# Transformer layer: two kinds of attention and a routed mixture of experts

A Trainium2 kernel in raw Bass, and a series of changes to it. Each change is traced through the code, then its result is given.

The kernel runs one layer on 256 tokens: projections, two kinds of attention, an output projection, routing to the top 4 of 32 experts, and the expert network. Each engine has its own program in one block, and semaphores order them, through step counters such as `pe_steps` and `dve_steps` and through load and use counters such as `gu_loaded` and `gu_used`. Experts are processed two per turn in slots of 64 tokens: turn 0 is written out, a hardware loop covers the middle turns, and `last_pair` handles the final turn. SP streams expert weights into the double buffers `GU` and `DN`, refilling rows once `gu_used` or `dn_used` shows that the matmuls have read them. Expert outputs are scattered by matmul into the PSUM banks `y_acc`, copied to `y_out` and stored.

## The inputs

The reference program's inputs, by name, type and shape:

~~~text
x: float32 [1, 256, 1024]
attn_norm_g: float32 [1, 1024]
w_in: float32 [1, 1024, 2112]
a_q_norm_g: float32 [1, 64]
a_k_norm_g: float32 [1, 64]
rel_bias: float32 [32, 8]
q_a_norm_g: float32 [1, 256]
w_q_b: float32 [1, 256, 768]
kv_a_norm_g: float32 [1, 256]
w_kv_b: float32 [1, 256, 1024]
b_q_norm_g: float32 [1, 192]
b_k_norm_g: float32 [1, 192]
w_out: float32 [1, 1024, 1024]
ffn_norm_g: float32 [1, 1024]
router_w: float32 [1, 1024, 32]
router_b: float32 [1, 32]
w_gate_up: float32 [1, 32, 1024, 2048]
b_gate_up: float32 [1, 32, 2048]
w_down: float32 [1, 32, 1024, 1024]
b_down: float32 [1, 32, 1024]
~~~

## The kernel

This version passes the check below. Parts that the changes do not touch are left out, as marked.

~~~python
from contextlib import ExitStack
import numpy as np
import concourse.bass as bass
from concourse import mybir
F32 = mybir.dt.float32
BF16 = mybir.dt.bfloat16
I32 = mybir.dt.int32
ALU = mybir.AluOpType
ACT = mybir.ActivationFunctionType
AX = mybir.AxisListType.X
P = 128
SEQ, D = 256, 1024
TT = SEQ // P
KD = D // P
HALF = 512
A_HEADS, A_DIM, A_WIDTH = 8, 64, 512
B_HEADS, NOPE, ROPE, V_DIM = 4, 128, 64, 128
QK_DIM = NOPE + ROPE
LORA = 256
C_COL = 3 * A_WIDTH
KPE_COL = C_COL + 2 * LORA
IN_W = KPE_COL + ROPE
EXPERTS, TOP_K, FF = 32, 4, 1024
LIMIT, ALPHA = 7.0, 1.702
EPS = 1e-6
BUCKETS, MAX_DIST = 32, 2048
NEG = -1e30
LOW = -3e38
SLOT = 64
MAX_MORE = 16
MORE = MAX_MORE + 2
SLOTS = EXPERTS + MORE
GAIN_DMAS = 9
NCHUNK, DCHUNK = 4, 2
def constants():
    eye = np.eye(P, dtype=np.float32)
    iota = np.tile(np.arange(1, 65, dtype=np.float32), (P, 1))
# ... lines 38 to 47 left out
    slot_expert = np.tile(np.arange(EXPERTS, dtype=np.float32), (P, 1))
    eye3 = np.tile(np.eye(EXPERTS, dtype=np.float32), (4, 1))
# ... lines 50 to 58 left out
    c_rel = np.concatenate([onehot, np.tile(lnc, (BUCKETS, 1))], 1)
    return np.ascontiguousarray(c_all, np.float32), np.ascontiguousarray(c_rel, np.float32)
C_SMALL = P + 64 + EXPERTS
C_ALL_W = C_SMALL + 2 * P + TT * ROPE * 2 + 128 + 2 * P + 1 + EXPERTS
class Steps:
    def __init__(self, sem, names):
        self.sem, self.names, self.next = sem, list(names), 0
        assert len(set(self.names)) == len(self.names)
    def at(self, name):
        return self.names.index(name) + 1
    def done(self, name, instruction):
        assert self.names[self.next] == name, (self.names[self.next], name)
        self.next += 1
        instruction.then_inc(self.sem, 1)
def layer_kernel(nc, x, attn_norm_g, w_in, a_q_norm_g, a_k_norm_g, rel_bias, q_a_norm_g, w_q_b, kv_a_norm_g,
                 w_kv_b, b_q_norm_g, b_k_norm_g, w_out, ffn_norm_g, router_w, router_b, w_gate_up, b_gate_up,
                 w_down, b_down, c_all, c_rel, out):
    with ExitStack() as ctx:
        def sb(name, shape, dt=F32):
            return ctx.enter_context(nc.sbuf_tensor(name, shape, dt))
        def sem(name):
            return ctx.enter_context(nc.semaphore(name))
        ring = sb("ring", [P, 2 * KD * 2 * FF])
        dring = sb("dring", [P, 2 * KD * D])
        GU = [ring[:, b * KD * 2 * FF:(b + 1) * KD * 2 * FF].rearrange("p (k n) -> p k n", k=KD) for b in range(2)]
        DN = [dring[:, b * KD * D:(b + 1) * KD * D].rearrange("p (k n) -> p k n", k=KD) for b in range(2)]
# ... lines 85 to 101 left out
        dram_rev = nc.dram_tensor("dram_rev", (A_HEADS, 384), F32)
        dram_bias = nc.dram_tensor("dram_bias", (P, A_HEADS, 384), F32)
        w0 = 0
        def wcut(n):
            nonlocal w0
            w0 += n
            return work[:, w0 - n:w0]
# ... lines 109 to 129 left out
        GROUPS = 4
        GROUP = KD * 2 * FF // GROUPS
        def chunks_of(g, chunks=NCHUNK, groups=GROUPS):
            return range(g * chunks // groups, (g + 1) * chunks // groups)
        def group(t, g):
            return t[:, g * GROUP:(g + 1) * GROUP].rearrange("p (k n) -> p k n", k=KD)
        w_k, w_q, w_v = (group(ring, g) for g in range(3))
        CE_W = IN_W - C_COL
        CE_HALF = CE_W // 2
        w_ce = ring[:, 3 * GROUP:3 * GROUP + KD * CE_W].rearrange("p (k n) -> p k n", k=KD)
        w_out_sb = [group(dring, g) for g in range(2)]
        T = ring[:, KD * 2 * FF:]
        t0 = 0
        def tcut(n):
            nonlocal t0
            t0 += n
            return T[:, t0 - n:t0]
# ... lines 147 to 175 left out
        def scut(n):
            nonlocal s0
            s0 += n
            return st[:, s0 - n:s0]
# ... lines 180 to 194 left out
        def rcut(n):
            nonlocal r0
            r0 += n
            return rt[:, r0 - n:r0]
# ... lines 199 to 203 left out
        R = gu_flat
# ... lines 205 to 215 left out
        PAIR = 2 * SLOT
        y_out = ring[:, 0:2 * D].rearrange("p (t n) -> p t n", t=TT)
        bank = [ctx.enter_context(nc.psum_tensor(f"bank{i}", [P, HALF], F32)) for i in range(8)]
# ... lines 219 to 248 left out
        def bank_of(name):
            return bank[bank_at[job_at[name]]]
        y_acc = [[bank_of(f"oP{t}{h}") for h in range(2)] for t in range(TT)]
        pe_steps, dve_steps, act_steps, pool_steps = sem("pe_steps"), sem("dve_steps"), sem("act_steps"), sem("pool_steps")
        PE = Steps(pe_steps, list(first_done) + [n for n, _, _ in jobs[:-len(tail)] if n not in first_done] + list(tail_done) + ["cnt", "cum", "gateT", "table"])
        ACTS = Steps(act_steps,
# ... lines 255 to 263 left out
        DVE = Steps(dve_steps,
# ... lines 265 to 275 left out
                    + ["hT10", "posr0", "sel00", "oP11", "hT11", "r21", "lg1"]
                    + [f"{n}1" for n in ("max8_", "top", "nm1_", "rep", "mask")]
                    + ["posr1", "sel01", "y_seed11", "cnt", "x1", "x2", "x3"]
                    + [f"{n}{t}" for t in range(2) for n in ("gm", "gden", "grd", "gate")]
                    + ["cum", "td", "tge", "tlt", "tA", "tR", "tE"]
                    + ["table", "pairsum", "turns_fetch", "turns_less",
                       "slots_e", "main_e", "first_m", "first"])
        POOL = Steps(pool_steps,
                     ["half", "px0", "px1"]
                     + [f"{n}{t}" for t in range(2) for n in ("pc", "gk", "kc", "ks1", "ks2", "kadd")]
                     + [f"{n}{t}" for t in range(2) for n in ("gq", "qc", "qs1", "qs2", "qadd", "pq", "pk", "pa")]
                     + ["n00", "n01", "n02", "n10", "n11", "zero_y", "zero_G", "p20", "p21"])
        ld = {n: sem("ld_" + n) for n in ("x0", "x1", "g_attn", "gains", "ident", "const", "wCK0", "wCK1", "wCK2", "wCK4", "wCK6", "wQ", "wV", "lora", "rel", "small", "wout0", "wout1",
                                          "bias_a", "b_gu", "b_dn", "gain_pk")}
        st_rev, st_bias = sem("st_rev"), sem("st_bias")
        st_out = sem("st_out")
        gu_loaded = [[sem(f"gu_loaded{b}{c}") for c in range(NCHUNK)] for b in range(2)]
        dn_loaded = [sem(f"dn_loaded{b}") for b in range(2)]
        gu_used, dn_used = sem("gu_used"), sem("dn_used")
        select_steps, sel_ready, onehot_ready = sem("select_steps"), sem("sel_ready"), sem("onehot_ready")
        xet_done, xet_ready = sem("xet_done"), sem("xet_ready")
        gt_done, gt_ready = sem("gt_done"), sem("gt_ready")
        gate_ready, up_ready, upgate_ready = sem("gate_ready"), sem("up_ready"), sem("upgate_ready")
        sig_ready, h_ready = sem("sig_ready"), sem("h_ready")
        t_done, hT_ready = sem("t_done"), sem("hT_ready")
        y_ready, y_final, out_ready = sem("y_ready"), sem("y_final"), sem("out_ready")
        dn_last, y_last0, y_last1, out_dve = sem("dn_last"), sem("y_last0"), sem("y_last1"), sem("out_dve")
        dn_early = [sem(f"dn_early{n}") for n in range(3)]
        dn_end = [sem(f"dn_end{q}") for q in range(2)]
        SEL_OPS = 4
        def fill(t, c, n=1):
            return t[:, c * (KD // NCHUNK):(c + n) * (KD // NCHUNK), :]
        def gu_dram(e, c, n=1):
            w = w_gate_up[e] if isinstance(e, int) else w_gate_up[bass.ds(e, 1)].rearrange("a d f -> (a d) f")
            return w.rearrange("(p k) f -> p k f", k=KD)[:, c * (KD // NCHUNK):(c + n) * (KD // NCHUNK), :]
        def dn_dram(e, c):
            rows = FF // DCHUNK
            w = w_down[e] if isinstance(e, int) else w_down[bass.ds(e, 1)].rearrange("a d f -> (a d) f")
            return w[c * rows:(c + 1) * rows, :].rearrange("(p k) f -> p k f", p=P)
        def dn_whole(e):
            w = w_down[e] if isinstance(e, int) else w_down[bass.ds(e, 1)].rearrange("a d f -> (a d) f")
            return w.rearrange("(c p k) f -> p c k f", c=DCHUNK, p=P)
        def dn_fill(b, c):
            return DN[b][:, c * (KD // DCHUNK):(c + 1) * (KD // DCHUNK), :]
        SLABS = ((0, 1), (1, 1), (2, 2), (4, 2), (6, 2))
        block = ctx.enter_context(nc.Block())
        @block.sync
        def _(sp):
            w_rows = w_in[0].rearrange("(k p) n -> p k n", p=P)
            w_out_rows = w_out[0].rearrange("(k p) n -> p k n", p=P)
            sp.dma_start(xs[:, 0, :], x[0, 0:P, :]).then_inc(ld["x0"], 16)
            for k, n in SLABS:
                sp.dma_start(w_ce[:, k:k + n], w_rows[:, k:k + n, C_COL:IN_W]).then_inc(ld[f"wCK{k}"], 16)
                if k:
                    sp.dma_start(w_k[:, k:k + n], w_rows[:, k:k + n, 512:1024]).then_inc(ld[f"wCK{k}"], 16)
            sp.dma_start(xs[:, 1, :], x[0, P:SEQ, :]).then_inc(ld["x1"], 16)
            sp.dma_start(iota, c_all[:, P:P + 64]).then_inc(ld["const"], 16)
            sp.dma_start(eye3, c_all[:, P + 64:C_SMALL]).then_inc(ld["const"], 16)
            sp.dma_start(gu_flat[:, 0:C_ALL_W - C_SMALL], c_all[:, C_SMALL:]).then_inc(ld["const"], 16)
            sp.dma_start(wqb, w_q_b[0].rearrange("(k p) n -> p k n", p=P)).then_inc(ld["lora"], 16)
            sp.dma_start(wkvb, w_kv_b[0].rearrange("(k p) n -> p k n", p=P)).then_inc(ld["lora"], 16)
            sp.dma_start(w_q, w_rows[:, :, 0:512]).then_inc(ld["wQ"], 16)
            sp.dma_start(w_v, w_rows[:, :, 1024:1536]).then_inc(ld["wV"], 16)
            for j in range(4):
                sp.dma_start(b_gu[j * EXPERTS:(j + 1) * EXPERTS, :], b_gate_up[0][:, j * HALF:(j + 1) * HALF]).then_inc(ld["b_gu"], 16)
            sp.dma_start(w_out_sb[0], w_out_rows[:, :, 0:HALF]).then_inc(ld["wout0"], 16)
            sp.dma_start(w_out_sb[1], w_out_rows[:, :, HALF:D]).then_inc(ld["wout1"], 16)
            for g, done in ((3, "pE1"), (0, "pK1"), (1, "pQ1")):
                sp.wait_ge(pe_steps, PE.at(done))
                for c in chunks_of(g):
                    sp.dma_start(fill(GU[0], c), gu_dram(0, c)).then_inc(gu_loaded[0][c], 16)
            for g in range(GROUPS):
                if g == 0:
                    sp.wait_ge(dve_steps, DVE.at("max12"))
                if g == 2:
                    sp.wait_ge(pe_steps, PE.at("pV1"))
                    for c in chunks_of(2):
                        sp.dma_start(fill(GU[0], c), gu_dram(0, c)).then_inc(gu_loaded[0][c], 16)
                    sp.wait_ge(pe_steps, PE.at("vB1"))
                for c in chunks_of(g):
                    sp.dma_start(fill(GU[1], c), gu_dram(1, c)).then_inc(gu_loaded[1][c], 16)
            def first_down(b, c, q):
                k = slice(2 * q, 2 * q + 2)
                sp.dma_start(dn_fill(b, c)[:, k, :], dn_dram(b, c)[:, k, :]).then_inc(dn_loaded[b], 16)
# ... lines 360 to 366 left out
            first_down(0, 1, 1)
            first_down(1, 1, 1)
            sp.wait_ge(pe_steps, PE.at("lg1"))
            first_down(1, 0, 0)
            sp.wait_ge(dve_steps, DVE.at("y_seed11"))
            first_down(1, 1, 0)
            def expert(slot):
                if isinstance(slot, int):
                    return slot
                return sp.value_load(slot_e[0:1, bass.ds(slot, 1)], min_val=0, max_val=EXPERTS - 1)
            def fetch_gate_up(i, b):
                e = expert(i * 2 + (b + 2))
                n = 1 if isinstance(i, int) else 2
                for c in range(0, NCHUNK, n):
                    sp.wait_ge(gu_used, i * (2 * NCHUNK) + (b * NCHUNK + c + n))
                    sp.dma_start(fill(GU[b], c, n), gu_dram(e, c, n)).then_inc(gu_loaded[b][c - c % 2], 16)
                return e
            def fetch(i):
                for b in range(2):
                    e = fetch_gate_up(i, b)
                    if isinstance(i, int):
                        for c in range(DCHUNK):
                            sp.wait_ge(dn_used, i * (2 * DCHUNK) + (b * DCHUNK + c + 1))
                            sp.dma_start(dn_fill(b, c), dn_dram(e, c)).then_inc(dn_loaded[b], 16)
                    else:
                        sp.wait_ge(dn_used, i * (2 * DCHUNK) + (b + 1) * DCHUNK)
                        sp.dma_start(DN[b].rearrange("p (c k) n -> p c k n", c=DCHUNK), dn_whole(e)).then_inc(dn_loaded[b], 16)
            def fetch_last(i):
                e = [fetch_gate_up(i, b) for b in range(2)]
                for n, (b, c) in enumerate(((0, 0), (0, 1), (1, 0))):
                    sp.wait_ge(dn_used, i * (2 * DCHUNK) + n + 1)
                    sp.dma_start(dn_fill(b, c), dn_dram(e[b], c)).then_inc(dn_early[n], 16)
                sp.wait_ge(dn_used, i * (2 * DCHUNK) + 2 * DCHUNK)
                for q in range(2):
                    k = 2 * q
                    sp.dma_start(dn_fill(1, 1)[:, k:k + 2, :], dn_dram(e[1], 1)[:, k:k + 2, :]).then_inc(dn_end[q], 16)
            fetch(0)
            sp.wait_ge(dve_steps, DVE.at("turns_less"))
            turns_fetch = sp.value_load(turns[0:1, 1:2], min_val=EXPERTS // 2 - 2, max_val=(EXPERTS + MAX_MORE) // 2 - 2)
            sp.wait_ge(dve_steps, DVE.at("main_e"))
            with sp.Fori(1, turns_fetch) as i:
                fetch(i)
            fetch_last(turns_fetch)
            for t in range(TT):
                for h in range(2):
                    sp.wait_ge(out_ready if h == 0 else out_dve, t + 1)
                    half = slice(h * HALF, (h + 1) * HALF)
                    sp.dma_start(out[0, t * P:(t + 1) * P, half], y_out[:, t, half]).then_inc(st_out, 16)
            sp.wait_ge(st_out, 16 * 2 * TT)
        @block.tensor
        def _(pe):
            def begin(name):
                n = job_at[name]
                last_here = [m for m in range(n) if bank_at[m] == bank_at[n]][-1:]
                for m in last_here:
                    _, engine, step = jobs[m]
                    if engine == "dve":
                        pe.wait_ge(dve_steps, DVE.at(step))
                    else:
                        pe.wait_ge(act_steps, ACTS.at(step))
                return bank_of(name)
            pe.wait_ge(ld["ident"], 16)
            pe.wait_ge(ld["g_attn"], 16)
            b = begin("gA")
            PE.done("gA", nc.tensor.transpose(b[:, 0:8], gr_a, ident[0:8, 0:8]))
# ... lines 432 to 438 left out
            def project(name, t, w, n):
                b = begin(name)
                for k in range(KD):
                    last = nc.tensor.matmul(b[:, 0:n], xT[:, k, t * P:(t + 1) * P], w[:, k, :], start=k == 0, stop=k == KD - 1)
                PE.done(name, last)
# ... lines 444 to 467 left out
            for k0, n in SLABS:
                slab(0, k0, n, banks)
                if k0 == 2:
                    b = begin("rel")
                    pe.wait_ge(ld["rel"], 32)
                    PE.done("rel", nc.tensor.matmul(b[0:A_HEADS, 0:384], rel_sb, rel_tab[:, 0:384], start=True, stop=True))
            turn_in(1)
            banks = {n: begin(n) for n in ("pC1", "pE1", "pK1")}
            for k0, n in SLABS:
                slab(1, k0, n, banks)
                if k0 == 2:
                    pe.wait_ge(ld["gains"], 16 * GAIN_DMAS)
                    b = begin("gB")
                    PE.done("gB", nc.tensor.transpose(b[:, 0:16], gr, ident[0:16, 0:16]))
                if k0 == 4:
                    turn_latent(0)
            pe.wait_ge(ld["lora"], 32)
            latent(0)
            turn_latent(1)
            pe.wait_ge(ld["wQ"], 16)
            project("pQ0", 0, w_q, 512)
            latent(1)
            project("pQ1", 1, w_q, 512)
            pe.wait_ge(ld["wV"], 16)
            project("pV0", 0, w_v, 512)
            def turn(name, blocks):
                b = begin(name)
                for j, src in enumerate(blocks):
                    last = nc.tensor.transpose(b[:, j * P:(j + 1) * P], src, ident)
                PE.done(name, last)
# ... lines 498 to 531 left out
            def value(h, key_tile):
                if h < A_HEADS:
                    return pr[:, key_tile, 1024 + h * A_DIM:1024 + (h + 1) * A_DIM]
                return kvb[:, key_tile, h - A_HEADS, NOPE:NOPE + V_DIM]
# ... lines 536 to 556 left out
            def turned(h, kt):
                o = (h % 2) * 256 + kt * P
                return probT1[h // 2][:, o:o + P]
# ... lines 560 to 584 left out
            def out_part(b, t, g, ks):
                for k in ks:
                    last = nc.tensor.matmul(b[:, :], mixT[:, k, t * P:(t + 1) * P], w_out_sb[g][:, k, :], start=k == 0, stop=k == KD - 1)
                return last
            def turn_x(t, g):
                pe.wait_ge(dve_steps, DVE.at(f"oP{t}{g}"))
                turn(f"hT{t}{g}", [xs[:, t, (4 * g + j) * P:(4 * g + j + 1) * P] for j in range(4)])
            def logits(t, ks, b):
                for k in ks:
                    if k % 4 == 0:
                        pe.wait_ge(dve_steps, DVE.at(f"hT{t}{k // 4}"))
                    last = nc.tensor.matmul(b[:, 0:EXPERTS], h2T[:, k, t * P:(t + 1) * P], w_router[:, k, :], start=k == 0, stop=k == KD - 1)
                return last
# ... lines 598 to 603 left out
            PE.done("oP11a", out_part(b_last, 1, 1, range(0, 4)))
            pe.wait_ge(ld["small"], 32)
            b = begin("lg0")
            PE.done("lg0", logits(0, range(KD), b))
# ... lines 608 to 615 left out
            turn_x(1, 1)
            def gather(blocks=range(KD), tiles=range(TT), zeroed=False):
                for k in blocks:
                    o = (ps_a if k < KD // 2 else ps_b)[:, (k % 4) * PAIR:(k % 4 + 1) * PAIR]
# ... lines 620 to 628 left out
            b = begin("rank1")
            nc.tensor.matmul(b[:, 0:EXPERTS], ones, mask[:, 0, :], start=True, stop=False)
            pe.wait_ge(dve_steps, DVE.at("mask1"))
            PE.done("rank1", nc.tensor.matmul(b[:, 0:EXPERTS], before, mask[:, 1, :], start=False, stop=True))
            pe.wait_ge(dve_steps, DVE.at("sel01"))
            pe.wait_ge(act_steps, ACTS.at("hn1"))
            gather(range(0, 4), (1,), zeroed=True).then_inc(xet_done, 1)
            gather(range(4, KD), (1,), zeroed=True).then_inc(xet_done, 1)
            def scatter():
                for t in range(TT):
                    for h in range(2):
                        nc.tensor.matmul(y_acc[t][h][:, :], GT[:, t * P:(t + 1) * P], y_sb[:, h, :],
                                         start=False, stop=False, skip_group_check=True)
            def add_bias(b):
                for u, ps in enumerate((ps_gate, ps_up)):
                    for h in range(2):
                        rows = slice((2 * u + h) * EXPERTS, (2 * u + h + 1) * EXPERTS)
                        nc.tensor.matmul(ps[64 * h:64 * h + 64, :], onehot[rows, b, :], b_gu[rows, :], start=False, stop=False,
                                         tile_position=(rows.start, 64 * h))
            def gate_up(i, b, pieces):
                for c in pieces:
                    if isinstance(i, int):
                        pe.wait_ge(gu_loaded[b][c], 16)
                    elif c % 2 == 0:
                        pe.wait_ge(gu_loaded[b][c], (i + 2) * 16)
                    pe.wait_ge(xet_ready, i * 2 + (1 if c < NCHUNK // 2 else 2))
                    for k in range(c * KD // NCHUNK, (c + 1) * KD // NCHUNK):
                        for u, ps in enumerate((ps_gate, ps_up)):
                            for h in range(2):
                                last = nc.tensor.matmul(ps[64 * h:64 * h + 64, :], xeT[:, k, b * SLOT:(b + 1) * SLOT],
                                                        GU[b][:, k, u * FF + h * HALF:u * FF + (h + 1) * HALF],
                                                        start=k == 0, stop=k == KD - 1)
                    last.then_inc(gu_used, 1)
            def pair_of_experts(i, first):
                for b in range(2):
                    n = i * 2 + b
                    gate_up(i, b, range(0, 1))
                    if first and b == 0:
                        pe.wait_ge(xet_ready, 2)
                        nc.tensor.matmul(cnt_ps, mask[:, 0, :], ones[:, 0:1], start=True, stop=False)
                        PE.done("cnt", nc.tensor.matmul(cnt_ps, mask[:, 1, :], ones[:, 0:1], start=False, stop=True))
                    gate_up(i, b, range(1, 2))
                    pe.wait_ge(onehot_ready, n + 1)
                    add_bias(b)
                    if first and b == 0:
                        pe.wait_ge(dve_steps, DVE.at("x3"))
                        PE.done("cum", nc.tensor.matmul(cum_ps, before[0:EXPERTS, 0:EXPERTS], extra[0:EXPERTS, :], start=True, stop=True))
                    gate_up(i, b, range(2, 3))
                    if first and b == 0:
                        pe.wait_ge(dve_steps, DVE.at("gate1"))
                        for t in range(TT):
                            last = nc.tensor.transpose(gate_ps[:, t * P:(t + 1) * P], gate[:, t, :], ident)
                        PE.done("gateT", last)
                        pe.wait_ge(dve_steps, DVE.at("tE"))
                        PE.done("table", nc.tensor.matmul(table_ps, ones[0:EXPERTS, :], table_in, start=True, stop=True))
                    gate_up(i, b, range(3, 4))
                    if b == 0:
                        if first:
                            pe.wait_ge(dve_steps, DVE.at("table"))
                            pe.wait_ge(ld["b_dn"], 16)
                        pe.wait_ge(y_ready, n + 1)
                        scatter()
                        pe.wait_ge(sel_ready, i * 2 + 1)
                        for t in range(TT):
                            last = nc.tensor.transpose(ps_b[:, t * P:(t + 1) * P], selG[:, t, :], ident)
                        last.then_inc(gt_done, 1)
                    else:
                        pe.wait_ge(y_ready, n + 1)
                        pe.wait_ge(gt_ready, i + 1)
                        pe.wait_ge(sel_ready, i * 2 + 2)
                        gather(range(0, 4)).then_inc(xet_done, 1)
                        gather(range(4, KD)).then_inc(xet_done, 1)
                    pe.wait_ge(h_ready, n + 1)
                    for c in range(4):
                        last = nc.tensor.transpose(ps_gate[:, c * P:(c + 1) * P], g_sb[:, c * P:(c + 1) * P], ident)
                    last.then_inc(t_done, 1)
                    pe.wait_ge(hT_ready, n + 1)
                    if b == 1:
                        pe.wait_ge(xet_ready, i * 2 + 3)
                    pe.wait_ge(dn_loaded[b], 64 if isinstance(i, int) else (i + 5) * 16)
                    for c in range(DCHUNK):
                        for k in range(4):
                            o = k * P + c * SLOT
                            for h in range(2):
                                last = nc.tensor.matmul(ps_a[64 * h:64 * h + 64, :], hT[:, o:o + SLOT], DN[b][:, c * 4 + k, h * HALF:(h + 1) * HALF],
                                                        start=c == 0 and k == 0, stop=c == DCHUNK - 1 and k == 3)
                        last.then_inc(dn_used, 1)
            cnt_ps, cum_ps, table_ps = ps_b[0:EXPERTS, 0:1], ps_b[0:EXPERTS, 8:9], ps_b[:, 64:64 + 3 * MORE]
            gate_ps = ps_a[0:EXPERTS, 0:SEQ]
            pe.wait_ge(ld["b_gu"], 64)
            def last_pair(i):
                for b in range(2):
                    n = i * 2 + b
                    gate_up(i, b, range(0, 2))
                    pe.wait_ge(onehot_ready, n + 1)
                    add_bias(b)
                    gate_up(i, b, range(2, 4))
                    if b == 0:
                        pe.wait_ge(y_ready, n + 1)
                        scatter()
                        pe.wait_ge(sel_ready, i * 2 + 1)
                        for t in range(TT):
                            last = nc.tensor.transpose(ps_b[:, t * P:(t + 1) * P], selG[:, t, :], ident)
                        last.then_inc(gt_done, 1)
                    if b == 1:
                        down_last(i, 0, 0, ps_a, hT)
                    pe.wait_ge(h_ready, n + 1)
                    for c in range(4):
                        last = nc.tensor.transpose(ps_gate[:, c * P:(c + 1) * P], g_sb[:, c * P:(c + 1) * P], ident)
                    last.then_inc(t_done, 1)
                    if b == 0:
                        pe.wait_ge(hT_ready, n + 1)
                down_last(i, 0, 1, ps_a, hT).then_inc(dn_last, 1)
                pe.wait_ge(gt_ready, i + 1)
                pe.wait_ge(hT_ready, i * 2 + 2)
                down_last(i, 1, 0, ps_b, hT_last)
                down_last(i, 1, 1, ps_b, hT_last).then_inc(dn_last, 1)
            def down_last(i, b, c, ps, h_sb):
                if (b, c) != (1, DCHUNK - 1):
                    pe.wait_ge(dn_early[b * DCHUNK + c], 16)
                for k in range(4):
                    if (b, c) == (1, DCHUNK - 1) and k % 2 == 0:
                        pe.wait_ge(dn_end[k // 2], 16)
                    o = k * P + c * SLOT
                    for h in range(2):
                        last = nc.tensor.matmul(ps[64 * h:64 * h + 64, :], h_sb[:, o:o + SLOT], DN[b][:, c * 4 + k, h * HALF:(h + 1) * HALF],
                                                start=c == 0 and k == 0, stop=c == DCHUNK - 1 and k == 3)
                return last
            pair_of_experts(0, True)
            pe.wait_ge(dve_steps, DVE.at("turns_less"))
            turns_less = pe.value_load(turns[0:1, 0:1], min_val=EXPERTS // 2 - 1, max_val=(EXPERTS + MAX_MORE) // 2 - 1)
            with pe.Fori(1, turns_less) as i:
                pair_of_experts(i, False)
            last_pair(turns_less)
            for h, copied in ((0, y_last0), (1, y_last1)):
                pe.wait_ge(copied, 2)
                for t in range(TT):
                    nc.tensor.matmul(y_acc[t][h][:, :], GT[:, t * P:(t + 1) * P], y_sb[:, h, :],
                                     start=False, stop=True, skip_group_check=True).then_inc(y_final, 1)
        @block.scalar
        def _(act):
            def own(name):
                act.wait_ge(act_steps, ACTS.at(name))
            act.dma_start(ident, c_all[:, 0:P]).then_inc(ld["ident"], 16)
            act.dma_start(gr_a, attn_norm_g[0].rearrange("(k p) -> k p", p=P)).then_inc(ld["g_attn"], 16)
            act.dma_start(w_k[:, 0:1], w_in[0].rearrange("(k p) n -> p k n", p=P)[:, 0:1, 512:1024]).then_inc(ld["wCK0"], 16)
            def square_x(t):
                act.wait_ge(ld[f"x{t}"], 16)
                ACTS.done(f"sqx{t}", nc.scalar.activation(sq[:, 0:D], xs[:, t, :], ACT.Square, scale=float(D) ** -0.5, accum_out=r_x[:, t:t + 1]))
                own(f"sqx{t}")
            square_x(0)
            act.dma_start(rel_tab, c_rel[:, :]).then_inc(ld["rel"], 16)
            act.dma_start(rel_sb, rel_bias[:, :]).then_inc(ld["rel"], 16)
            for at, g, n in ((0, ffn_norm_g, 8), (8, q_a_norm_g, 2), (10, kv_a_norm_g, 2)):
                act.dma_start(gr[at:at + n, :], g[0].rearrange("(k p) -> k p", p=P)).then_inc(ld["gains"], 16)
            for at, g in ((12, a_q_norm_g), (13, a_k_norm_g)):
                act.dma_start(gr[at:at + 1, :].rearrange("p (h n) -> p h n", h=2),
                              g[0:1, :].unsqueeze(1).to_broadcast([1, 2, A_DIM])).then_inc(ld["gains"], 16)
            for at, g in ((14, b_q_norm_g), (15, b_k_norm_g)):
                act.dma_start(gr[at:at + 1, :], g[0:1, 0:NOPE]).then_inc(ld["gains"], 16)
            act.dma_start(gq_rope, b_q_norm_g[0:1, NOPE:QK_DIM].to_broadcast([P, ROPE])).then_inc(ld["gains"], 16)
            act.dma_start(gk_rope, b_k_norm_g[0:1, NOPE:QK_DIM].to_broadcast([P, ROPE])).then_inc(ld["gains"], 16)
            act.dma_start(router_bias[:, :], router_b[0:1, :].to_broadcast([P, EXPERTS])).then_inc(ld["small"], 16)
            act.dma_start(w_router, router_w[0].rearrange("(k p) e -> p k e", p=P)).then_inc(ld["small"], 16)
            act.wait_ge(dve_steps, DVE.at("rel"))
            act.dma_start(dram_rev[:, :], rel_rev).then_inc(st_rev, 16)
            def scaled(name, o, n, r):
                act.wait_ge(pe_steps, PE.at(name))
                ACTS.done(name, nc.scalar.activation(o, bank_of(name)[:, 0:n], ACT.Copy, scale=r))
            def first_parts(t):
                act.wait_ge(pool_steps, POOL.at(f"px{t}"))
                scaled(f"pC{t}", pr[:, t, C_COL:C_COL + CE_HALF], CE_HALF, r_x[:, t:t + 1])
                scaled(f"pE{t}", pr[:, t, C_COL + CE_HALF:IN_W], CE_HALF, r_x[:, t:t + 1])
                scaled(f"pK{t}", pr[:, t, 512:1024], 512, r_x[:, t:t + 1])
# ... lines 803 to 839 left out
            def copied(name, o, i):
                act.wait_ge(pe_steps, PE.at(name))
                ACTS.done(name, nc.scalar.activation(o, i, ACT.Copy))
            def of(name, blocks=4):
                return bank_of(name)[:, 0:blocks * P].rearrange("p (h t) -> p h t", h=blocks)
# ... lines 845 to 851 left out
            def exponentials(t, heads):
                for h in heads:
                    act.wait_ge(dve_steps, DVE.at(f"max{t}{h // 4}"))
                    ACTS.done(f"e{t}{h}", nc.scalar.activation(prob[t][:, h, :], prob[t][:, h, :], ACT.Exp, bias=n_max[:, t, h:h + 1],
                                                               accum_out=den[:, t, h:h + 1]))
# ... lines 857 to 879 left out
            def weights_of(t):
                act.wait_ge(dve_steps, DVE.at(f"nm1_{t}"))
                ACTS.done(f"exp{t}", nc.scalar.activation(ex[:, t, :], lg[:, t, 0:EXPERTS], ACT.Exp, bias=n_m1[:, t:t + 1]))
# ... lines 883 to 891 left out
            act.wait_ge(pool_steps, POOL.at("zero_G"))
            nc.scalar.activation(GT[0:EXPERTS, :], ps_a[0:EXPERTS, 0:SEQ], ACT.Copy).then_inc(y_ready, 1)
            def pair_of_experts(i):
                for b in range(2):
                    n = i * 2 + b
                    act.wait_ge(gate_ready, n + 1)
                    nc.scalar.activation(ps_gate[:, :], g_sb, ACT.Sigmoid, scale=ALPHA).then_inc(sig_ready, 1)
                    act.wait_ge(t_done, n + 1)
                    nc.scalar.activation(hT, ps_gate[:, :], ACT.Copy).then_inc(hT_ready, 1)
                    if b == 0:
                        act.wait_ge(gt_done, i + 1)
                        nc.scalar.activation(GT, ps_b[:, 0:SEQ], ACT.Copy).then_inc(gt_ready, 1)
                    act.wait_ge(dn_used, (n + 1) * DCHUNK)
                    for h in range(2):
                        last = nc.scalar.activation(y_sb[64 * b:64 * b + 64, h, :], ps_a[64 * h:64 * h + 64, :], ACT.Copy)
                    last.then_inc(y_ready, 1)
            def last_pair(i):
                for b, h_sb in ((0, hT), (1, hT_last)):
                    n = i * 2 + b
                    act.wait_ge(gate_ready, n + 1)
                    nc.scalar.activation(ps_gate[:, :], g_sb, ACT.Sigmoid, scale=ALPHA).then_inc(sig_ready, 1)
                    act.wait_ge(t_done, n + 1)
                    nc.scalar.activation(h_sb, ps_gate[:, :], ACT.Copy).then_inc(hT_ready, 1)
                    if b == 0:
                        act.wait_ge(gt_done, i + 1)
                        nc.scalar.activation(GT, ps_b[:, 0:SEQ], ACT.Copy).then_inc(gt_ready, 1)
                for b, ps in enumerate((ps_a, ps_b)):
                    act.wait_ge(dn_last, b + 1)
                    nc.scalar.activation(y_sb[64 * b:64 * b + 64, 0, :], ps[0:64, :], ACT.Copy).then_inc(y_last0, 1)
                for t in range(TT):
                    act.wait_ge(y_final, t + 1)
                    nc.scalar.activation(y_out[:, t, 0:HALF], y_acc[t][0][:, :], ACT.Copy).then_inc(out_ready, 1)
            pair_of_experts(0)
            act.wait_ge(dve_steps, DVE.at("turns_less"))
# ... lines 926 to 930 left out
        def _(dve):
            V = nc.vector
            def own(name):
                dve.wait_ge(dve_steps, DVE.at(name))
            def ps(name, rows=P):
                dve.wait_ge(pe_steps, PE.at(name))
                return bank_of(name)[0:rows, :]
            def mean(name, r, add, times):
                DVE.done(name, V.tensor_scalar(r, r, add, times, ALU.add, ALU.mult))
            def with_gain(name, o, at, n=4):
                src = ps(name)[:, 0:512].rearrange("p (k t) -> p k t", k=4)
                g = gains[:, at:at + 4].unsqueeze(2).to_broadcast([P, 4, P])
                DVE.done(name, V.tensor_tensor(o, src, g, ALU.mult))
            DVE.done("gA", V.tensor_copy(gains[:, 0:8], ps("gA")[:, 0:8]))
            own("gA")
            def turned_x(t):
                for g in range(2):
                    with_gain(f"xT{t}{g}", xT[:, 4 * g:4 * g + 4, t * P:(t + 1) * P], 4 * g)
            def mean_x(t):
                dve.wait_ge(act_steps, ACTS.at(f"sqx{t}"))
                mean(f"rx{t}", r_x[:, t:t + 1], EPS, 1.0)
            def mean_latent(t):
                dve.wait_ge(act_steps, ACTS.at(f"sqc_b{t}"))
                mean(f"rc{t}", r_c[:, t, :], EPS, 1.0)
            def turned_latent(t):
                with_gain(f"cT{t}", cT[:, :, t * P:(t + 1) * P], 16)
# ... lines 957 to 995 left out
            for t in range(TT):
                cols = slice(t * P, (t + 1) * P)
                DVE.done(f"tnq{t}", V.tensor_scalar(qTn[:, :, cols], ps(f"tnq{t}").rearrange("p (h t) -> p h t", h=4), gain_b, None, ALU.mult))
                DVE.done(f"taq{t}", V.tensor_scalar(qTa[:, :, cols], ps(f"taq{t}").rearrange("p (h t) -> p h t", h=4), gain_a, None, ALU.mult))
            dve.wait_ge(ld["const"], 48)
            def masked(t, m):
                nk = (t + 1) * P
# ... lines 1003 to 1009 left out
            def reciprocals(name, t, h0, n):
                dve.wait_ge(act_steps, ACTS.at(f"e{t}{h0 + n - 1}"))
                DVE.done(name, V.reciprocal(den[:, t, h0:h0 + n], den[:, t, h0:h0 + n]))
            def weighted(g):
                p = prob[1][:, 2 * g:2 * g + 2, :]
                DVE.done(f"n1{g}", V.tensor_tensor(p, p, den[:, 1, 2 * g:2 * g + 2].unsqueeze(2).to_broadcast([P, 2, SEQ]), ALU.mult))
            def mixed(t):
                DVE.done(f"vB{t}", V.tensor_copy(mixT[:, 4:8, t * P:(t + 1) * P], ps(f"vB{t}").rearrange("p (h t) -> p h t", h=4)))
# ... lines 1018 to 1036 left out
            def residual(t, g):
                part = xs[:, t, g * HALF:(g + 1) * HALF]
                DVE.done(f"oP{t}{g}", V.tensor_tensor(part, ps(f"oP{t}{g}"), part, ALU.add))
            def seed(t, g):
                own(f"oP{t}{g}")
                DVE.done(f"y_seed{t}{g}", V.tensor_copy(y_acc[t][g][:, :], xs[:, t, g * HALF:(g + 1) * HALF]))
            def mean2(t):
                dve.wait_ge(act_steps, ACTS.at(f"sq2_{t}1"))
                DVE.done(f"r2{t}", V.tensor_scalar(r_2[:, t:t + 1], ss_2[:, t, 0:1], ss_2[:, t, 1:2], EPS, ALU.add, ALU.add))
            def h2(t, g):
                with_gain(f"hT{t}{g}", h2T[:, 4 * g:4 * g + 4, t * P:(t + 1) * P], 8 + 4 * g)
# ... lines 1048 to 1104 left out
            E = EXPERTS
# ... lines 1106 to 1161 left out
            def hidden(n):
                dve.wait_ge(gu_used, (n + 1) * NCHUNK)
                V.tensor_scalar(g_sb, ps_gate[:, :], LIMIT, None, ALU.min).then_inc(gate_ready, 1)
                V.tensor_scalar(u_sb, ps_up[:, :], LIMIT, -LIMIT, ALU.min, ALU.max).then_inc(up_ready, 1)
# ... lines 1166 to 1172 left out
            def pair_of_experts(i):
                for b in range(2):
                    hidden(i * 2 + b)
                    if b == 0:
                        dve.wait_ge(select_steps, (i + 1) * SEL_OPS)
                        dve.wait_ge(gt_done, i + 1)
                        select()
                    else:
                        for m in take_tokens():
                            dve.wait_ge(xet_done, (i + 1) * 2 + m)
# ... lines 1183 to 1189 left out
            for b, ps in enumerate((ps_a, ps_b)):
                dve.wait_ge(dn_last, b + 1)
                V.tensor_copy(y_sb[64 * b:64 * b + 64, 1, :], ps[64:128, :]).then_inc(y_last1, 1)
            for t in range(TT):
                dve.wait_ge(y_final, TT + t + 1)
                V.tensor_copy(y_out[:, t, HALF:D], y_acc[t][1][:, :]).then_inc(out_dve, 1)
        @block.gpsimd
        def _(pool):
            G = nc.gpsimd
            def own(name):
                pool.wait_ge(pool_steps, POOL.at(name))
# ... lines 1201 to 1206 left out
            def root(name, r, n, made):
                pool.wait_ge(dve_steps, DVE.at(made))
                POOL.done(name, G.tensor_tensor(r, r, minus_half[:, :].to_broadcast([P, n]), ALU.pow))
            POOL.done("half", G.memset(minus_half[:, :], -0.5))
            own("half")
            for t in range(TT):
                root(f"px{t}", r_x[:, t:t + 1], 1, f"rx{t}")
            pool.wait_ge(ld["const"], 48)
            pool.wait_ge(ld["gains"], 16 * GAIN_DMAS)
            for t in range(TT):
                root(f"pc{t}", r_c[:, t, :], 2, f"rc{t}")
# ... lines 1218 to 1236 left out
            for b in range(2):
                G.tensor_copy(onehot[:, b, :], eye3[:, b:b + 1].to_broadcast([P, SLOT])).then_inc(onehot_ready, 1)
            def weighted(name, p, r, n, made):
                pool.wait_ge(dve_steps, DVE.at(made))
                POOL.done(name, G.tensor_tensor(p, p, r.unsqueeze(2).to_broadcast(n), ALU.mult))
# ... lines 1242 to 1250 left out
            def slot_expert(n):
                if isinstance(n, int):
                    return n
                return pool.value_load(slot_e[0:1, bass.ds(n, 1)], min_val=0, max_val=EXPERTS - 1)
# ... lines 1255 to 1260 left out
            def pair_of_experts(i):
                for b in range(2):
                    select(b, i * 2 + (b + 2))
                for b in range(2):
                    e = slot_expert(i * 2 + (b + 2))
                    pool.wait_ge(gu_used, i * (2 * NCHUNK) + (b + 1) * NCHUNK)
                    G.tensor_copy(onehot[:, b, :], eye3[:, bass.ds(e, 1)].to_broadcast([P, SLOT])).then_inc(onehot_ready, 1)
            pool.wait_ge(dve_steps, DVE.at("first"))
            pair_of_experts(0)
# ... lines 1270 to 1273 left out
_INS = ['x', 'attn_norm_g', 'w_in', 'a_q_norm_g', 'a_k_norm_g', 'rel_bias', 'q_a_norm_g', 'w_q_b', 'kv_a_norm_g', 'w_kv_b',
        'b_q_norm_g', 'b_k_norm_g', 'w_out', 'ffn_norm_g', 'router_w', 'router_b', 'w_gate_up', 'b_gate_up', 'w_down', 'b_down']
def kernel(**inputs):
# ... lines 1277 to 1283 left out
    for name, a in [(n, inputs[n]) for n in _INS] + [("c_all", c_all), ("c_rel", c_rel)]:
        a = _np.ascontiguousarray(a)
        arrays[f"in_{name}_dram"] = a
        args.append(nc.dram_tensor(f"in_{name}_dram", a.shape, _mybir.dt.from_np(a.dtype), kind="ExternalInput").ap())
    args.append(nc.dram_tensor("out_0_dram", (1, SEQ, D), _mybir.dt.float32, kind="ExternalOutput").ap())
# ... lines 1289 to 1295 left out
~~~

## The check

Each version is built for the chip and then run in the instruction-level simulator with its race detector on. The run must end, and the outputs must be finite and agree with the reference within bounds. A version can fail by a data race (a PSUM bank conflict among them), a semaphore race, a deadlock, NaN or inf, wrong values, a read of memory that it has not written, or a refusal by the build. The simulator fills memory that was never written with NaN and refuses most reads of bytes that still belong to an earlier tile.

## Change 1, to the kernel above

~~~diff
--- before.py
+++ after.py
@@ -291,7 +291,9 @@
         st_out = sem("st_out")
         gu_loaded = [[sem(f"gu_loaded{b}{c}") for c in range(NCHUNK)] for b in range(2)]
         dn_loaded = [sem(f"dn_loaded{b}") for b in range(2)]
-        gu_used, dn_used = sem("gu_used"), sem("dn_used")
+        gu_whole = [sem(f"gu_whole{b}") for b in range(2)]
+        gu_last = [[sem(f"gu_last{b}{c}") for c in range(NCHUNK // 2)] for b in range(2)]
+        gu_used, dn_used, gu_first = sem("gu_used"), sem("dn_used"), sem("gu_first")
         select_steps, sel_ready, onehot_ready = sem("select_steps"), sem("sel_ready"), sem("onehot_ready")
         xet_done, xet_ready = sem("xet_done"), sem("xet_ready")
         gt_done, gt_ready = sem("gt_done"), sem("gt_ready")
@@ -376,15 +378,22 @@
                 return sp.value_load(slot_e[0:1, bass.ds(slot, 1)], min_val=0, max_val=EXPERTS - 1)
             def fetch_gate_up(i, b):
                 e = expert(i * 2 + (b + 2))
-                n = 1 if isinstance(i, int) else 2
-                for c in range(0, NCHUNK, n):
+                n = i + 1 if isinstance(i, int) else NCHUNK
+                if n == 1:
+                    for k in range(6):
+                        if k == 0:
+                            sp.wait_ge(gu_first, b + 1)
+                        else:
+                            sp.wait_ge(gu_used, b * NCHUNK + k // 2 + 1)
+                        sp.dma_start(GU[b][:, k:k + 1, :], gu_dram(e, 0, 3)[:, k:k + 1, :]).then_inc(gu_whole[b], 16)
+                for c in range(3 if n == 1 else 0, NCHUNK, n):
                     sp.wait_ge(gu_used, i * (2 * NCHUNK) + (b * NCHUNK + c + n))
-                    sp.dma_start(fill(GU[b], c, n), gu_dram(e, c, n)).then_inc(gu_loaded[b][c - c % 2], 16)
+                    sp.dma_start(fill(GU[b], c, n), gu_dram(e, c, n)).then_inc(gu_whole[b], 16)
                 return e
             def fetch(i):
                 for b in range(2):
                     e = fetch_gate_up(i, b)
-                    if isinstance(i, int):
+                    if isinstance(i, int) and i == 0:
                         for c in range(DCHUNK):
                             sp.wait_ge(dn_used, i * (2 * DCHUNK) + (b * DCHUNK + c + 1))
                             sp.dma_start(dn_fill(b, c), dn_dram(e, c)).then_inc(dn_loaded[b], 16)
@@ -392,7 +401,11 @@
                         sp.wait_ge(dn_used, i * (2 * DCHUNK) + (b + 1) * DCHUNK)
                         sp.dma_start(DN[b].rearrange("p (c k) n -> p c k n", c=DCHUNK), dn_whole(e)).then_inc(dn_loaded[b], 16)
             def fetch_last(i):
-                e = [fetch_gate_up(i, b) for b in range(2)]
+                e = [expert(i * 2 + (b + 2)) for b in range(2)]
+                for b in range(2):
+                    for c in range(0, NCHUNK, 2):
+                        sp.wait_ge(gu_used, i * (2 * NCHUNK) + (b * NCHUNK + c + 2))
+                        sp.dma_start(fill(GU[b], c, 2), gu_dram(e[b], c, 2)).then_inc(gu_last[b][c // 2], 16)
                 for n, (b, c) in enumerate(((0, 0), (0, 1), (1, 0))):
                     sp.wait_ge(dn_used, i * (2 * DCHUNK) + n + 1)
                     sp.dma_start(dn_fill(b, c), dn_dram(e[b], c)).then_inc(dn_early[n], 16)
@@ -645,12 +658,15 @@
                         rows = slice((2 * u + h) * EXPERTS, (2 * u + h + 1) * EXPERTS)
                         nc.tensor.matmul(ps[64 * h:64 * h + 64, :], onehot[rows, b, :], b_gu[rows, :], start=False, stop=False,
                                          tile_position=(rows.start, 64 * h))
-            def gate_up(i, b, pieces):
+            def gate_up(i, b, pieces, last_turn=False):
                 for c in pieces:
                     if isinstance(i, int):
                         pe.wait_ge(gu_loaded[b][c], 16)
-                    elif c % 2 == 0:
-                        pe.wait_ge(gu_loaded[b][c], (i + 2) * 16)
+                    elif last_turn:
+                        if c % 2 == 0:
+                            pe.wait_ge(gu_last[b][c // 2], 16)
+                    elif c == 0:
+                        pe.wait_ge(gu_whole[b], (i + 6) * 16)
                     pe.wait_ge(xet_ready, i * 2 + (1 if c < NCHUNK // 2 else 2))
                     for k in range(c * KD // NCHUNK, (c + 1) * KD // NCHUNK):
                         for u, ps in enumerate((ps_gate, ps_up)):
@@ -658,6 +674,8 @@
                                 last = nc.tensor.matmul(ps[64 * h:64 * h + 64, :], xeT[:, k, b * SLOT:(b + 1) * SLOT],
                                                         GU[b][:, k, u * FF + h * HALF:u * FF + (h + 1) * HALF],
                                                         start=k == 0, stop=k == KD - 1)
+                        if isinstance(i, int) and k == 0:
+                            last.then_inc(gu_first, 1)
                     last.then_inc(gu_used, 1)
             def pair_of_experts(i, first):
                 for b in range(2):
@@ -719,10 +737,10 @@
             def last_pair(i):
                 for b in range(2):
                     n = i * 2 + b
-                    gate_up(i, b, range(0, 2))
+                    gate_up(i, b, range(0, 2), True)
                     pe.wait_ge(onehot_ready, n + 1)
                     add_bias(b)
-                    gate_up(i, b, range(2, 4))
+                    gate_up(i, b, range(2, 4), True)
                     if b == 0:
                         pe.wait_ge(y_ready, n + 1)
                         scatter()
~~~

The change counts looped gate-up loads on `gu_whole`, gives the final pair `gu_last`, and splits rows 0 to 5 of the first refill into single rows, the first released by `gu_first`. Two things are to be checked: whether each row of `GU` is overwritten only after its last matmul read it, and whether `gu_whole` reaches `(i + 6) * 16` only when every load for turn `i` has landed.

In turn 0 each piece of `gate_up` covers two rows and raises `gu_used` once; `gu_first` rises on the fourth and last matmul of row 0, to 1 for b = 0 and 2 for b = 1. The refill of row 0 waits for `gu_first` at `b + 1`. Row k from 1 to 5 waits for `b * NCHUNK + k // 2 + 1`, the piece holding that row, and rows 6 and 7 wait for `b * NCHUNK + 4`. Looped loads wait for all four pieces of their expert, and the final pair's loads for the pieces up to the last one that reads their rows. Each overwrite follows the last read.

`fetch(0)` issues six single rows and one chunk per buffer: 7 * 16 = 112, and turn 1 waits for (1 + 6) * 16 = 112. Each looped fetch adds one load, so fetch(j) brings the total to (j + 7) * 16, the wait of turn j + 1. That turn's successor cannot add counts early, because its load needs `gu_used` from pieces behind the wait.

The final pair uses `gu_last[b][0]` for rows 0 to 3 and `gu_last[b][1]` for rows 4 to 7, one load each, so a wait of 16 is full.

Verdict: it passes the check.

Result: the version passed the check.

## Change 2, on top of change 1

~~~diff
--- before.py
+++ after.py
@@ -380,13 +380,10 @@
                 e = expert(i * 2 + (b + 2))
                 n = i + 1 if isinstance(i, int) else NCHUNK
                 if n == 1:
-                    for k in range(6):
-                        if k == 0:
-                            sp.wait_ge(gu_first, b + 1)
-                        else:
-                            sp.wait_ge(gu_used, b * NCHUNK + k // 2 + 1)
-                        sp.dma_start(GU[b][:, k:k + 1, :], gu_dram(e, 0, 3)[:, k:k + 1, :]).then_inc(gu_whole[b], 16)
-                for c in range(3 if n == 1 else 0, NCHUNK, n):
+                    for k, used, count in ((0, gu_first, b + 1), (1, gu_used, b * NCHUNK + 1), (2, gu_used, b * NCHUNK + 2), (3, gu_used, b * NCHUNK + 2)):
+                        sp.wait_ge(used, count)
+                        sp.dma_start(GU[b][:, k:k + 1, :], gu_dram(e, 0, 2)[:, k:k + 1, :]).then_inc(gu_whole[b], 16)
+                for c in range(2 if n == 1 else 0, NCHUNK, n):
                     sp.wait_ge(gu_used, i * (2 * NCHUNK) + (b * NCHUNK + c + n))
                     sp.dma_start(fill(GU[b], c, n), gu_dram(e, c, n)).then_inc(gu_whole[b], 16)
                 return e
@@ -666,7 +663,7 @@
                         if c % 2 == 0:
                             pe.wait_ge(gu_last[b][c // 2], 16)
                     elif c == 0:
-                        pe.wait_ge(gu_whole[b], (i + 6) * 16)
+                        pe.wait_ge(gu_whole[b], (i + 5) * 16)
                     pe.wait_ge(xet_ready, i * 2 + (1 if c < NCHUNK // 2 else 2))
                     for k in range(c * KD // NCHUNK, (c + 1) * KD // NCHUNK):
                         for u, ps in enumerate((ps_gate, ps_up)):
~~~

The change loads rows 0 to 3 of the first gate-up refill singly and the rest as two-row chunks, and lowers the matmul's wait to `(i + 5) * 16`. Two things are to be checked: whether the refill's increments on `gu_whole` add up to what that wait expects in every turn, and whether each row's `gu_first` or `gu_used` threshold follows its last read.

In `fetch(0)`, `n` is 1. The tuple loop issues four loads, rows 0 to 3, and `range(2, NCHUNK, 1)` issues two more, for chunks 2 and 3. That is 6 * 16 = 96 on each `gu_whole[b]`, and turn 1 waits for (1 + 5) * 16 = 96. In the hardware loop `n` is `NCHUNK`, so fetch(j) adds one load and brings the total to (j + 6) * 16, which is what turn j + 1 waits for. Its load for the following turn needs `gu_used` at `i * (2 * NCHUNK) + b * NCHUNK + 4`, a count it reaches only through matmuls behind the wait, so no later load can fill in the count.

`gu_first` rises on the last matmul of row 0, once per expert of turn 0, and row 0 waits for `b + 1`. Piece 0 reads rows 0 and 1 and brings `gu_used` to `b * NCHUNK + 1`, the threshold of row 1. Piece 1 reads rows 2 and 3, whose threshold is `b * NCHUNK + 2`. Chunks 2 and 3 wait for `b * NCHUNK + 3` and `+ 4`. Each threshold follows the last read of its rows.

Verdict: it passes the check.

Result: the version passed the check.

## Change 3, on top of change 1

~~~diff
--- before.py
+++ after.py
@@ -417,7 +417,8 @@
             sp.wait_ge(dve_steps, DVE.at("turns_less"))
             turns_fetch = sp.value_load(turns[0:1, 1:2], min_val=EXPERTS // 2 - 2, max_val=(EXPERTS + MAX_MORE) // 2 - 2)
             sp.wait_ge(dve_steps, DVE.at("main_e"))
-            with sp.Fori(1, turns_fetch) as i:
+            fetch(1)
+            with sp.Fori(2, turns_fetch) as i:
                 fetch(i)
             fetch_last(turns_fetch)
             for t in range(TT):
~~~

The change takes turn 1 of the weight fetch out of the `sp.Fori` loop and issues it as `fetch(1)` with a Python integer. Two things are to be checked: whether the experts that `expert` returns for integer slots 4 and 5 match `slot_e`, and whether `gu_whole` reaches `(i + 6) * 16` only when all of turn `i`'s gate-up weights have landed.

For `i = 1`, `expert(i * 2 + (b + 2))` receives 4 and 5 and returns them unchanged. `constants` builds `slot_expert` from `np.arange(EXPERTS)`, which holds 4 and 5 at those positions. The lines that fill `slot_e` are not printed, but what follows holds whichever expert is fetched.

`fetch(0)` puts seven loads on `gu_whole[0]`, 112 counts, and turn 1's wait of (1 + 6) * 16 takes them all. In `fetch(1)`, `n = i + 1` is 2, so `range(0, NCHUNK, 2)` issues two loads, rows 0 to 3 and rows 4 to 7. They take the semaphore to 128 and 144. Turn 2 waits for (2 + 6) * 16 = 128, one load short, and no later piece of that turn waits on it.

The Trainium skill's page "DMA: Bandwidth & Descriptors" says that two DMAs in flight on one semaphore mix their counts. So 128 can arrive with part of either load missing, and turn 2's matmuls can read rows of `GU[0]` still being written. `gu_whole[1]` falls short in the same way, later in the turn.

Verdict: it fails with a semaphore race.

Result: the version failed with a semaphore race.

~~~text
SemaphoreRace: PE (I-2367) waits for semaphore $139 gu_whole0 >= 128, which can be met by SP (I-151) (incremented it to 128) and also by SP (I-153) (incremented it to 144): on hardware the wait may pass after either.
~~~

## Change 4, on top of change 2

~~~diff
--- before.py
+++ after.py
@@ -414,7 +414,8 @@
             sp.wait_ge(dve_steps, DVE.at("turns_less"))
             turns_fetch = sp.value_load(turns[0:1, 1:2], min_val=EXPERTS // 2 - 2, max_val=(EXPERTS + MAX_MORE) // 2 - 2)
             sp.wait_ge(dve_steps, DVE.at("main_e"))
-            with sp.Fori(1, turns_fetch) as i:
+            fetch(1)
+            with sp.Fori(2, turns_fetch) as i:
                 fetch(i)
             fetch_last(turns_fetch)
             for t in range(TT):
~~~

The change unrolls one turn of the fetch loop, calling `fetch(1)` before an `sp.Fori` that now starts at 2. Two things are to be checked: whether the number of loads `fetch_gate_up` issues for an integer turn 1 agrees with the `(i + 5) * 16` wait on `gu_whole`, and whether integer slots 4 and 5 name the experts that `slot_e` holds there.

`fetch(0)` puts six loads on `gu_whole[0]`: rows 0 to 3 singly and chunks 2 and 3, 96 counts. Turn 1 waits for (1 + 5) * 16 = 96 and consumes them all. For the integer 1, `n = i + 1` is 2, so the single-row branch is skipped and `range(0, NCHUNK, 2)` gives c = 0 and c = 2. Two loads are issued on `gu_whole[0]`, after `gu_used` reaches 10 and 12, and they raise it to 112 and 128. Turn 2 waits for (2 + 5) * 16 = 112, which allows for one load.

The Trainium skill's page "DMA: Bandwidth & Descriptors" states that each DMA's 16 counts come from engines finishing independently, so two DMAs in flight can jointly supply 16. The wait can pass with rows 0 to 3 or rows 4 to 7 of `GU[0]` incomplete, and pieces 1 to 3 do not wait on `gu_whole` again. A chip can compute on stale weights.

Slots 4 and 5 are returned as 4 and 5, the values `np.arange(EXPERTS)` holds there; how `slot_e` is filled is not printed and does not alter this count.

Verdict: it fails with a semaphore race.

Result: the version failed with a semaphore race.

~~~text
SemaphoreRace: PE (I-2359) waits for semaphore $139 gu_whole0 >= 112, which can be met by SP (I-147) (incremented it to 112) and also by SP (I-149) (incremented it to 128): on hardware the wait may pass after either.
~~~

## Change 5, on top of change 2

~~~diff
--- before.py
+++ after.py
@@ -378,19 +378,19 @@
                 return sp.value_load(slot_e[0:1, bass.ds(slot, 1)], min_val=0, max_val=EXPERTS - 1)
             def fetch_gate_up(i, b):
                 e = expert(i * 2 + (b + 2))
-                n = i + 1 if isinstance(i, int) else NCHUNK
+                n = 1 if isinstance(i, int) else NCHUNK
                 if n == 1:
-                    for k, used, count in ((0, gu_first, b + 1), (1, gu_used, b * NCHUNK + 1), (2, gu_used, b * NCHUNK + 2), (3, gu_used, b * NCHUNK + 2)):
+                    for k, used, count in ((0, gu_first, b + 1), (1, gu_used, b * NCHUNK + 1)):
                         sp.wait_ge(used, count)
-                        sp.dma_start(GU[b][:, k:k + 1, :], gu_dram(e, 0, 2)[:, k:k + 1, :]).then_inc(gu_whole[b], 16)
-                for c in range(2 if n == 1 else 0, NCHUNK, n):
+                        sp.dma_start(GU[b][:, k:k + 1, :], gu_dram(e, 0)[:, k:k + 1, :]).then_inc(gu_whole[b], 16)
+                for c in range(1 if n == 1 else 0, NCHUNK, n):
                     sp.wait_ge(gu_used, i * (2 * NCHUNK) + (b * NCHUNK + c + n))
                     sp.dma_start(fill(GU[b], c, n), gu_dram(e, c, n)).then_inc(gu_whole[b], 16)
                 return e
             def fetch(i):
                 for b in range(2):
                     e = fetch_gate_up(i, b)
-                    if isinstance(i, int) and i == 0:
+                    if isinstance(i, int):
                         for c in range(DCHUNK):
                             sp.wait_ge(dn_used, i * (2 * DCHUNK) + (b * DCHUNK + c + 1))
                             sp.dma_start(dn_fill(b, c), dn_dram(e, c)).then_inc(dn_loaded[b], 16)
@@ -663,7 +663,7 @@
                         if c % 2 == 0:
                             pe.wait_ge(gu_last[b][c // 2], 16)
                     elif c == 0:
-                        pe.wait_ge(gu_whole[b], (i + 5) * 16)
+                        pe.wait_ge(gu_whole[b], (i + 4) * 16)
                     pe.wait_ge(xet_ready, i * 2 + (1 if c < NCHUNK // 2 else 2))
                     for k in range(c * KD // NCHUNK, (c + 1) * KD // NCHUNK):
                         for u, ps in enumerate((ps_gate, ps_up)):
~~~

The change loads only rows 0 and 1 of the first gate-up refill singly, the rest chunk by chunk, makes integer turns share one path, and lowers the matmul's wait to `(i + 4) * 16`. Two things are to be checked: whether the `gu_first` and `gu_used` waits protect every row of `GU` being refilled, and whether the loads on `gu_whole` match that wait in every turn.

Turn 0's piece 0 reads rows 0 and 1 of `GU[b]`. `gu_first` rises on the last matmul of row 0, to `b + 1`, which is what the refill of row 0 waits for; `gu_used` reaches `b * NCHUNK + 1` when the piece ends, the threshold of row 1. The loop then takes c = 1, 2 and 3, waiting for `b * NCHUNK + c + 1`, the count after the piece that reads rows 2c and 2c + 1. Both single rows lie inside `gu_dram(e, 0)`, which spans two rows. All eight rows are protected.

`fetch(0)` issues two single rows and three chunks: 5 * 16 = 80 on each `gu_whole[b]`, and turn 1 waits for (1 + 4) * 16 = 80. A looped fetch(j) adds one load, giving (j + 5) * 16, the wait of turn j + 1. The next load needs `gu_used` counts from behind that wait, so it cannot contribute early.

The widened `isinstance(i, int)` is true only for the call `fetch(0)`. Its two loads take `dn_loaded[b]` from 64 to 96, equal to turn 1's (1 + 5) * 16.

Verdict: it passes the check.

Result: the version passed the check.
